# A change to a kernel

A Trainium2 kernel in Tile. Each change is traced through the code before it is run; then its result is given, and at the end why.

## The reference

~~~python
import math
import jax, jax.numpy as jnp
from jax import lax
import numpy as np
D_MODEL = 2048
BATCH = 1
SEQ = 1024
DEPTH = 1
D_MIX = D_MODEL
POOL_WIDTH = D_MIX // 2
SSM_WIDTH = D_MIX - POOL_WIDTH
POOL_WINDOWS = (2, 4, 8, 16)
N_POOL_GROUPS = len(POOL_WINDOWS)
POOL_GROUP = POOL_WIDTH // N_POOL_GROUPS
SSM_GROUP = 16
N_SSM_GROUPS = SSM_WIDTH // SSM_GROUP
SSM_STATE = 64
PLE_DIM = 256
EPS = 1e-6
DT_MIN = 1e-3
DT_MAX = 1e-1
A_RE_MAX = -1e-4
kernel_name = "hybrid_pool_s5_parallel_heads"
def rmsnorm(x, gain):
    x32 = x.astype(jnp.float32)
    y = x32 * lax.rsqrt(jnp.mean(x32 * x32, axis=-1, keepdims=True) + EPS)
    return (y * gain.astype(jnp.float32)).astype(x.dtype)
def pool_mixer(u, w_pool, pool_scale):
    B, L, _ = u.shape
    ug = u.astype(jnp.float32).reshape(B, L, N_POOL_GROUPS, POOL_GROUP)
    t = jnp.arange(L)
    outs = []
    for g, w in enumerate(POOL_WINDOWS):
        v = ug[:, :, g]
        cs = jnp.cumsum(v, axis=1)
        lagged = jnp.pad(cs, ((0, 0), (w, 0), (0, 0)))[:, :L]
        count = jnp.minimum(t + 1, w).astype(jnp.float32)[None, :, None]
        outs.append((cs - lagged) / count - v)
    pooled = jnp.stack(outs, axis=2)
    mixed = jnp.einsum('blgc,gcd->blgd', pooled, w_pool.astype(jnp.float32))
    out = mixed.reshape(B, L, POOL_WIDTH) * pool_scale.astype(jnp.float32)
    return out.astype(u.dtype)
def _scan_combine(e1, e2):
    ar1, ai1, br1, bi1 = e1
    ar2, ai2, br2, bi2 = e2
    ar = ar2 * ar1 - ai2 * ai1
    ai = ar2 * ai1 + ai2 * ar1
    br = ar2 * br1 - ai2 * bi1 + br2
    bi = ar2 * bi1 + ai2 * br1 + bi2
    return (ar, ai, br, bi)
def ssm_mixer(u, a_re, a_im, log_dt, b_re, b_im, c_re, c_im, d_skip, w_glu):
    B, L, _ = u.shape
    f32 = jnp.float32
    u32 = u.astype(f32).reshape(B, L, N_SSM_GROUPS, SSM_GROUP)
    lam_re = jnp.minimum(a_re.astype(f32), A_RE_MAX)
    lam_im = a_im.astype(f32)
    dt = jnp.exp(log_dt.astype(f32))[:, None]
    mag = jnp.exp(lam_re * dt)
    ang = lam_im * dt
    ab_re = mag * jnp.cos(ang)
    ab_im = mag * jnp.sin(ang)
    den = lam_re * lam_re + lam_im * lam_im
    n_re = ab_re - 1.0
    n_im = ab_im
    q_re = (n_re * lam_re + n_im * lam_im) / den
    q_im = (n_im * lam_re - n_re * lam_im) / den
    br = b_re.astype(f32)
    bi = b_im.astype(f32)
    bb_re = q_re[..., None] * br - q_im[..., None] * bi
    bb_im = q_re[..., None] * bi + q_im[..., None] * br
    bu_re = jnp.einsum('blgc,gnc->blgn', u32, bb_re)
    bu_im = jnp.einsum('blgc,gnc->blgn', u32, bb_im)
    shp = (1, L, N_SSM_GROUPS, SSM_STATE)
    a_re_t = jnp.broadcast_to(ab_re[None, None], shp)
    a_im_t = jnp.broadcast_to(ab_im[None, None], shp)
    _, _, s_re, s_im = lax.associative_scan(
        _scan_combine, (a_re_t, a_im_t, bu_re, bu_im), axis=1)
    y = (jnp.einsum('blgn,gcn->blgc', s_re, c_re.astype(f32))
         - jnp.einsum('blgn,gcn->blgc', s_im, c_im.astype(f32))
         + d_skip.astype(f32).reshape(N_SSM_GROUPS, SSM_GROUP) * u32)
    y = y.reshape(B, L, SSM_WIDTH)
    g = jax.nn.gelu(y)
    hg = g @ w_glu.astype(f32)
    out = hg[..., :SSM_WIDTH] * jax.nn.sigmoid(hg[..., SSM_WIDTH:])
    return out.astype(u.dtype)
def setup_inputs(seed: int = 0) -> dict:
    key = jax.random.key(seed)
    ks = jax.random.split(key, 20)
    f32 = jnp.float32
    n = lambda k, shape, s: jax.random.normal(k, shape, f32) * s
    x = jax.random.normal(ks[0], (BATCH, SEQ, D_MODEL), f32)
    p = jax.random.normal(ks[1], (DEPTH, BATCH, SEQ, PLE_DIM), f32)
    norm_gain = 1.0 + n(ks[2], (DEPTH, D_MODEL), 0.02)
    w_in = n(ks[3], (DEPTH, D_MODEL, 2 * D_MIX), D_MODEL ** -0.5)
    w_pool = n(ks[4], (DEPTH, N_POOL_GROUPS, POOL_GROUP, POOL_GROUP), POOL_GROUP ** -0.5)
    pool_scale = 1.0 + n(ks[5], (DEPTH, POOL_WIDTH), 0.02)
    a_re = -0.5 + n(ks[6], (DEPTH, N_SSM_GROUPS, SSM_STATE), 0.01)
    a_im = (math.pi * jnp.arange(SSM_STATE, dtype=f32))[None, None, :] + n(
        ks[7], (DEPTH, N_SSM_GROUPS, SSM_STATE), 0.01)
    log_dt = jax.random.uniform(ks[8], (DEPTH, N_SSM_GROUPS), f32,
                                math.log(DT_MIN), math.log(DT_MAX))
    b_scale = (2.0 * SSM_GROUP) ** -0.5
    b_re = n(ks[9], (DEPTH, N_SSM_GROUPS, SSM_STATE, SSM_GROUP), b_scale)
    b_im = n(ks[10], (DEPTH, N_SSM_GROUPS, SSM_STATE, SSM_GROUP), b_scale)
    c_scale = SSM_STATE ** -0.5
    c_re = n(ks[11], (DEPTH, N_SSM_GROUPS, SSM_GROUP, SSM_STATE), c_scale)
    c_im = n(ks[12], (DEPTH, N_SSM_GROUPS, SSM_GROUP, SSM_STATE), c_scale)
    d_skip = n(ks[13], (DEPTH, SSM_WIDTH), 1.0)
    w_glu = n(ks[14], (DEPTH, SSM_WIDTH, 2 * SSM_WIDTH), SSM_WIDTH ** -0.5)
    w_out = n(ks[15], (DEPTH, D_MIX, D_MODEL), D_MIX ** -0.5)
    w_ple = n(ks[16], (DEPTH, PLE_DIM, D_MODEL), PLE_DIM ** -0.5)
    w_ple_gate = n(ks[17], (DEPTH, D_MODEL, D_MODEL), D_MODEL ** -0.5)
    final_gain = 1.0 + n(ks[18], (D_MODEL,), 0.02)
    return {"x": x, "p": p, "norm_gain": norm_gain, "w_in": w_in, "w_pool": w_pool,
            "pool_scale": pool_scale, "a_re": a_re, "a_im": a_im, "log_dt": log_dt,
            "b_re": b_re, "b_im": b_im, "c_re": c_re, "c_im": c_im, "d_skip": d_skip,
            "w_glu": w_glu, "w_out": w_out, "w_ple": w_ple, "w_ple_gate": w_ple_gate,
            "final_gain": final_gain}
def reference(x, p, norm_gain, w_in, w_pool, pool_scale, a_re, a_im, log_dt, b_re, b_im,
              c_re, c_im, d_skip, w_glu, w_out, w_ple, w_ple_gate, final_gain):
    h = x
    for i in range(DEPTH):
        hn = rmsnorm(h, norm_gain[i])
        proj = hn @ w_in[i]
        pool_in = proj[..., :POOL_WIDTH]
        pool_gate = proj[..., POOL_WIDTH:2 * POOL_WIDTH]
        ssm_in = proj[..., 2 * POOL_WIDTH:2 * POOL_WIDTH + SSM_WIDTH]
        ssm_gate = proj[..., 2 * POOL_WIDTH + SSM_WIDTH:]
        ya = pool_mixer(pool_in, w_pool[i], pool_scale[i]) * jax.nn.silu(pool_gate)
        yb = ssm_mixer(ssm_in, a_re[i], a_im[i], log_dt[i], b_re[i], b_im[i],
                       c_re[i], c_im[i], d_skip[i], w_glu[i]) * jax.nn.silu(ssm_gate)
        h = h + jnp.concatenate([ya, yb], axis=-1) @ w_out[i]
        h = h + (p[i] @ w_ple[i]) * jax.nn.sigmoid(h @ w_ple_gate[i])
    return rmsnorm(h, final_gain)
_drawn_inputs = setup_inputs
def setup_inputs(seed=0):
    import zlib
    import numpy as np
    out = dict(_drawn_inputs(seed))
    spreads = {}
    factors = {'norm_gain': 5.666,
     'pool_scale': 22.026,
     'a_re': 64.0,
     'a_im': 41.92,
     'log_dt': 42.184,
     'b_re': 58.896,
     'b_im': 58.88,
     'c_re': 59.28,
     'c_im': 58.264,
     'final_gain': 8.054,
     'p': 7.946,
     'w_ple': 7.938,
     'w_ple_gate': 8.0}
    for name, (base, spread) in spreads.items():
        noise = np.random.default_rng([zlib.crc32(name.encode()), seed]).standard_normal(out[name].shape)
        drawn = base * np.exp(spread * noise) if base else spread * noise
        out[name] = __import__('jax').numpy.asarray(drawn.astype(out[name].dtype))
    for name, factor in factors.items():
        out[name] = (out[name] * factor).astype(out[name].dtype)
    return out
~~~

## The kernel

This version passes the check below. Parts that the changes do not touch are left out, as marked.

~~~python
from contextlib import ExitStack
import concourse.bass as bass
import concourse.tile as tile
from concourse import mybir
from concourse._compat import with_exitstack
from concourse.masks import make_identity
F32 = mybir.dt.float32
F32R = mybir.dt.float32r
I32 = mybir.dt.int32
AF = mybir.ActivationFunctionType
ALU = mybir.AluOpType
PSUM = bass.MemoryType.PSUM
DRAM = bass.MemoryType.DRAM
P = 128
L = 1024
HT = 512
D = 2048
KD = D // P
W = 1024
# ... lines 20 to 24 left out
NC = L // T
# ... lines 26 to 31 left out
X0, X1, X2 = 4, 6, 12
NW = 6
@with_exitstack
def hybrid_trunk(ctx: ExitStack, tc: tile.TileContext, x, p, norm_gain, w_in, w_pool, pool_scale,
# ... lines 36 to 38 left out
    sp = nc.sync
# ... lines 40 to 60 left out
    dr = ctx.enter_context(tc.tile_pool(name="dr", bufs=1, space=DRAM))
    ctx.enter_context(tc.manual_schedule())
    xT_d = dr.tile([D, L], F32, name="xT_d")
    u_d = dr.tile([W, T, NC], F32, name="u_d")
    g_d = dr.tile([W, T, NC], F32, name="g_d")
    sg_d = dr.tile([W, L], F32, name="sg_d")
    pg_d = dr.tile([W, L], F32, name="pg_d")
    ya_d = dr.tile([W, L], F32, name="ya_d")
    yb_d = dr.tile([W, L], F32, name="yb_d")
    cm_d = dr.tile([5, 4, 4 * P, HT], F32, name="cm_d")
    e_d = dr.tile([3 * HT, L], F32, name="e_d")
    en_d = dr.tile([L, HT], F32, name="en_d")
    ps_d = dr.tile([3 * HT, L], F32, name="ps_d")
    wl_d = dr.tile([D, HT], F32, name="wl_d")
    z_d = dr.tile([3 * HT, L], F32, name="z_d")
    gq_d = dr.tile([W, L], F32, name="gq_d")
# ... lines 77 to 79 left out
    def st(dt=F32, shape=(P, HT), name="st"):
        return st_p.tile(list(shape), dt, tag="st", name=name)
    def slot(name):
        return s_p.tile([P, 2, HT], F32R, tag="S", name=name)
    def aux(name="aux"):
        return aux_p.tile([P, HT], F32, tag="aux", name=name)
    def f(ap):
        return ap.bitcast(F32)
    def tt(eng, o, a, b, op):
        eng.tensor_tensor(out=o, in0=a, in1=b, op=op)
    def ts(eng, o, a, s1, op0, s2=None, op1=None):
        if op1 is None:
            eng.tensor_scalar(out=o, in0=a, scalar1=s1, scalar2=None, op0=op0)
        else:
            eng.tensor_scalar(out=o, in0=a, scalar1=s1, scalar2=s2, op0=op0, op1=op1)
# ... lines 95 to 124 left out
    rstd = cst.tile([P, L], F32, tag="rs", name="rstd")
# ... lines 126 to 128 left out
    steps = []
    def chunk(ap, nk):
        chunks.append({"ap": ap, "nk": nk, "raw": None, "last": None})
        return len(chunks) - 1
    def step(ch, kk, mats, pre=(), post=()):
        chunks[ch]["last"] = len(steps)
        steps.append({"ch": ch, "kk": kk, "mats": mats, "pre": list(pre), "post": list(post),
                      "w": None, "nw": 1, "dur": 1.28 * len(mats)})
    def wide_step(ch, mats, post=()):
        if ch is not None:
            chunks[ch]["last"] = len(steps)
        steps.append({"ch": ch, "kk": None, "mats": mats, "pre": [], "post": list(post),
                      "w": None, "nw": 0 if ch is None else 2, "dur": 0.64 * len(mats)})
    acts = {}
    banks = {}
# ... lines 144 to 149 stand in the diff
        for e in list(late):
            e[0] -= 1
            if e[0] < 0 or every:
                late.remove(e)
                sp.dma_start(out=e[1], in_=e[2])
    def load(c):
        ch = chunks[c]
        ch["raw"] = r_p.tile([P, 4, P], F32, tag="raw", name="raw")
        o = ch["raw"][:, 0:ch["nk"]]
        if len(ch["ap"].shape) == 2:
            o = o.rearrange("p a c -> p (a c)")
        sp.dma_start(out=o, in_=ch["ap"])
    def split(s):
        sd = steps[s]
        if sd["ch"] is None and sd["kk"] is None:
            return
        if sd["kk"] == "s":
# ... lines 167 to 170 left out
            tt(dve, w[1], src, f(w[0]), ALU.subtract)
# ... lines 172 to 180 left out
        tt(dve, w[:, 1], raw, f(w[:, 0]), ALU.subtract)
        sd["w"] = w
    def split_wide(raw):
# ... lines 184 to 186 left out
        tt(dve, lo, raw, f(hi), ALU.subtract)
        return hi, lo
    def run_mats(s):
        sd = steps[s]
        w = sd["w"]
        if sd["kk"] == "s":
            key, new, slab, prod, stop = sd["mats"]
# ... lines 194 to 196 left out
            for kp in range(4):
                a = acts[slab, prod, kp]
                for wi, ai in ((0, 0), (0, 1), (1, 0)):
                    pe.matmul(out=banks[key], lhsT=w[wi][:, kp], rhs=a[:, ai],
# ... lines 201 to 203 left out
        if sd["kk"] is None:
            for key, new, ak, cols, wk, start, stop, *part in sd["mats"]:
                part = part[0] if part else slice(0, HT)
# ... lines 207 to 210 left out
                for j, (ai, b) in enumerate(((0, hi), (0, lo), (1, hi))):
                    pe.matmul(out=banks[key][:, part], lhsT=a[:, ai, cols], rhs=b[:, part],
                              start=start and j == 0, stop=stop and j == 2)
            return
        for key, ks, start, stop in sd["mats"]:
            if start:
                banks[key] = mm_p.tile([P, HT], F32, tag="mm", name="mm")
        for i in range(2):
            for j, (wi, ai) in enumerate(((0, 0), (0, 1), (1, 0))):
# ... lines 220 to 229 left out
                return
            load(c)
            state["load"] += 1
    def emit(s):
        emit_loads()
        emit_stores()
        while (state["split"] <= min(s + SA, len(steps) - 1)
               and sum(d["nw"] for d in steps[s:state["split"] + 1]) <= NW):
            ch = steps[state["split"]]["ch"]
            if ch is not None and ch >= state["load"]:
                emit_loads()
                if ch >= state["load"]:
                    break
            split(state["split"])
            state["split"] += 1
# ... lines 245 to 250 stand in the diff
                    bg.remove(g)
            clock[1] += 2.56
        run_mats(s)
        clock[0] += sd["dur"]
        for fn in sd["post"]:
            fn()
        sd["w"] = None
    def block(wap, ks, halves, akey, bkey, post):
        n = len(ks)
        for c0 in range(0, n, 4):
            nk = min(4, n - c0)
            ch = chunk(wap[:, c0:c0 + nk], nk)
            for kk in range(0, nk, 2):
                k = c0 + kk
                mats = [((bkey, h), [(akey(ks[k + i]), h) for i in range(2)], k == 0, k + 2 == n)
# ... lines 266 to 268 left out
    def mm():
        return mm_p.tile([P, HT], F32, tag="mm", name="mm")
    PRODS = ("11", "12", "s2", "s3", "s1", "s4", "22")
    def unit_load(u, w, ks, c1, c2):
        u["raw"] = q_p.tile([P, 2, 4, 2, 256], F32, tag="Q", name="wq")
        for kh in range(2):
            k0 = ks + 4 * kh
            if c2 == c1 + 256:
                sp.dma_start(out=u["raw"][:, kh].rearrange("p k n c -> p k (n c)"),
                             in_=w[:, k0:k0 + 4, c1:c1 + 512])
            else:
                for n, c in enumerate((c1, c2)):
                    sp.dma_start(out=u["raw"][:, kh, :, n], in_=w[:, k0:k0 + 4, c:c + 256])
    def unit(u, name, slab, post):
        def quad(kh, n):
            return u["raw"][:, kh, :, n]
        def sums(i):
            if i == 2:
                u["t3"] = s_p.tile([P, 4, 256], F32, tag="S", name="t3")
                tt(dve, u["t3"], quad(1, 1), quad(0, 1), ALU.subtract)
            elif i == 3:
                tt(dve, quad(0, 1), quad(0, 1), quad(0, 0), ALU.subtract)
            elif i == 4:
                tt(dve, quad(0, 0), quad(0, 0), u["t3"], ALU.add)
            elif i == 8:
                tt(dve, quad(1, 0), quad(1, 0), quad(0, 0), ALU.subtract)
        wq = {"11": lambda: quad(0, 0), "12": lambda: quad(1, 0), "s2": lambda: quad(0, 0),
              "s3": lambda: u["t3"], "s1": lambda: quad(0, 1), "s4": lambda: quad(1, 1),
              "22": lambda: quad(1, 0)}
        bank = {"11": "a", "12": "f", "s2": "a", "s3": "e", "s1": "a", "s4": "a", "22": "e"}
        new = {"11": mm, "12": mm, "s3": aux}
        s0 = len(steps)
        for i, prod in enumerate(PRODS):
            for b in range(2):
                def src(prod=prod, b=b, i=2 * i + b):
                    sums(i)
                    return wq[prod]()[:, :, b * P:(b + 1) * P]
                steps.append({"ch": None, "kk": "s", "src": src, "pre": [], "w": None, "nw": 2,
                              "mats": ((name, bank[prod], b), new.get(prod), slab, prod, None),
                              "post": [lambda prod=prod, b=b: post(prod, b)], "dur": 2.72})
        return s0
    cmt = {}
    def pair(src, i, h):
        return src[i * P:(i + 1) * P, h * HT:(h + 1) * HT]
    def sums_load(j, src, kp, pr_):
        q = [s_p.tile([P, 2, HT], F32, tag="S", name="cq") for _ in range(2)]
        cmt["q", j, kp] = q
# ... lines 316 to 331 stand in the diff
            i = cm_d[j, int(prod[1]) - 1, kp * P:(kp + 1) * P]
        else:
            i = pair(src, pr_[int(prod[1]) - 1], int(prod[0]) - 1)
        sp.dma_start(out=f(sl[:, 1]), in_=i)
    def comb_split(slab, j, prod, kp):
        sl = cmt.pop((j, prod, kp))
        acts[slab, prod, kp] = sl
        act.copy(out=sl[:, 0], in_=f(sl[:, 1]))
        tt(dve, sl[:, 1], f(sl[:, 1]), f(sl[:, 0]), ALU.subtract)
    xq = {}
    def x_load(h, j, half=None):
        def ld(o, c, n):
            sp.dma_start(out=o, in_=x[h * HT:(h + 1) * HT, c:c + n].rearrange(
                "(t q) c -> q t c", q=P))
        if h and j == 7:
            xq[h, j] = [st(name="xl").rearrange("p (t c) -> p t c", t=4) for _ in range(2)]
# ... lines 348 to 362 left out
    def x_proc(h, j, ds=(0, 1)):
        for d in ds:
            xr = xq[h, j][d]
            k = 2 * j + d
            b = aux()
# ... lines 368 to 374 left out
            stt(sl[:, 1], xt, parT[:, k:k + 1], f(sl[:, 0]), ALU.mult, ALU.subtract)
            store(xT_d[k * P:(k + 1) * P, h * HT:(h + 1) * HT], xt, 2)
    def x_sq(h, j):
        junk = st(name="junk")
        xr = xq.pop((h, j))
# ... lines 380 to 385 left out
        w = xq.pop(("w", h, j))
# ... lines 387 to 398 left out
    def x_rstd_b(h):
        b = aux()
        dg = xq.pop(("dg", h))
# ... lines 402 to 407 left out
    def u_post(mb):
        def post(h):
            o = st(name="u")
            b = banks.pop((("u", mb), h))
            tt(dve, o.rearrange("p (t k) -> p k t", t=T), b.rearrange("p (k t) -> p k t", t=T),
               rs(h).rearrange("p (k t) -> p k t", t=T), ALU.mult)
            store(u_d[mb * P:(mb + 1) * P, :, h * 64:(h + 1) * 64],
# ... lines 415 to 417 left out
    def gate_post(nm, mb, dst):
        def post(h):
            b = banks.pop(((nm, mb), h))
# ... lines 421 to 424 left out
            if h:
                for i in range(2):
                    s, b = held.pop(0)
                    tt(dve, s, s, b, ALU.mult)
                    store(dst[mb * P:(mb + 1) * P, i * HT:(i + 1) * HT], s, 2)
# ... lines 430 to 435 left out
    def u_raw(mb):
        o = xq["u", mb] = st(name="u")
        dve.tensor_copy(out=o.rearrange("p (t k) -> p t k", t=T),
                        in_=banks.pop((("u", mb), 0)).rearrange("p (k t) -> p t k", t=T))
    def u_scale(mb):
        o = xq.pop(("u", mb))
        ov = o.rearrange("p (t k) -> p t k", t=T)
        tt(dve, ov, ov, rs(0).rearrange("p (k t) -> p t k", t=T), ALU.mult)
        store(u_d[mb * P:(mb + 1) * P, :, 0:64], ov)
    NH = 4
    first = {}
    for h in range(2):
        for c0 in range(0, KD, 4):
# ... lines 449 to 455 left out
            for kk, mb in chs:
                k = c0 + kk
                first.setdefault((h, k // 2), len(steps))
                last = k + 2 == KD
                step(*chs[kk, mb], [((("u", mb), h), [(("hn", k), h), (("hn", k + 1), h)],
                                     k == 0, last)],
                     post=[lambda mb=mb, h=h: u_post(mb)(h) if h else u_raw(mb)] if last else ())
    for (h, j), at in first.items():
        at = max(1, at - X1)
        if h or j:
            steps[at]["pre"].append(lambda h=h, j=j: x_proc(h, j))
        steps[at + 1 if h else 3 + 20 * j // 7]["pre"].append(lambda h=h, j=j: x_sq(h, j))
        if h or j >= X0:
            steps[max(1, at - X2)]["pre"].append(lambda h=h, j=j: x_load(h, j))
    for h in range(2):
        at = first[h, 7] - 4
        steps[at]["pre"].append(lambda h=h: x_rstd_a(h))
# ... lines 473 to 479 stand in the diff
    def wait(n):
        for _ in range(n):
            yield
    def both(*gens):
        gens = list(gens)
        while gens:
            gens = [g for g in gens if next(g, "end") != "end"]
            yield
    def ss_prep():
        qa = q_p.tile([P, 4096], F32, tag="Q", name="qa")
        qb = q_p.tile([P, 4096], F32, tag="Q", name="qb")
        PR = qa[:, 0:576].rearrange("p (i g) -> p i g", i=9)
        PI = qa[:, 576:1152].rearrange("p (i g) -> p i g", i=9)
        tmp = qa[:, 1152:2176].rearrange("p (i g) -> p i g", i=16)
        big = qa[:, 2176:3200]
# ... lines 495 to 501 left out
        for j in range(2):
            sp.dma_start(out=nav[:, 0, j], in_=a_re[0])
            sp.dma_start(out=nav[:, 1, j], in_=a_im[0])
        sp.dma_start(out=tmp[:, 0], in_=log_dt[0].partition_broadcast(P))
        nb = qb[0:64, 0:2048].rearrange("g (q c) -> g q c", c=C)
        for r, src in enumerate((b_re, b_im)):
            sp.dma_start(out=qb[0:64, r * 1024:(r + 1) * 1024],
                         in_=src[0].rearrange("g n c -> g (n c)"))
        yield from wait(NAW)
        b = aux()
# ... lines 512 to 514 left out
        LR, LI, DT, MG, AN, K_, R_, E_, S_, CO, QR, QI, X1, X2 = (tmp[:, i] for i in range(1, 15))
        ts(dve, LR, b[:, 0:64], A_RE_MAX, ALU.min)
        dve.tensor_copy(out=LI, in_=b[:, 64:128])
        def exp(o, a):
            ts(pool, R_, a, -87.0, ALU.max, 88.0, ALU.min)
            ts(pool, K_, R_, 1.4426950408889634, ALU.mult, MAGIC, ALU.add)
            ts(pool, K_, K_, MAGIC, ALU.subtract)
# ... lines 522 to 533 left out
        tt(pool, X1, LR, LR, ALU.mult)
        tt(pool, X2, LI, LI, ALU.mult)
        tt(pool, X1, X1, X2, ALU.add)
        exp(DT, tmp[:, 0])
        yield from wait(4)
        for j in range(2):
            b = aux()
# ... lines 541 to 547 left out
            yield
        dve.reciprocal(out=X1, in_=X1)
        tt(pool, X2, LR, DT, ALU.mult)
        exp(MG, X2)
        yield from wait(4)
        tt(pool, AN, LI, DT, ALU.mult)
        ts(pool, K_, AN, 0.15915494309189535, ALU.mult, MAGIC, ALU.add)
        ts(pool, K_, K_, MAGIC, ALU.subtract)
# ... lines 556 to 559 left out
        yield from wait(2)
# ... lines 561 to 572 left out
        tt(pool, QR, QR, X1, ALU.mult)
        tt(pool, QI, PI[:, 7], LR, ALU.mult)
        tt(pool, X2, E_, LI, ALU.mult)
        tt(pool, QI, QI, X2, ALU.subtract)
        tt(pool, QI, QI, X1, ALU.mult)
        for lo, n in ((7, 1), (6, 2), (4, 4)):
# ... lines 579 to 585 left out
            tt(pool, PR[:, dst], PR[:, dst], o1, ALU.subtract)
# ... lines 587 to 596 left out
        tt(pool, AR2, AR2, tA, ALU.subtract)
# ... lines 598 to 604 left out
        ts(pool, X1, QI, sgn[:, 0:1], ALU.mult)
        ts(pool, X2, QR, sgn[:, 1:2], ALU.mult)
        tt(pool, pr["M1"], b1, bc(QR), ALU.mult)
        tt(pool, bt, b2, bc(X1), ALU.mult)
# ... lines 609 to 612 left out
        yield from wait(13)
# ... lines 614 to 616 left out
        yield
# ... lines 618 to 620 left out
        return v[:, i0:i0 + T, g0:g0 + 4].rearrange("p i g -> p g i").unsqueeze(3).to_broadcast(
            [P, 4, T, C])
    def bi4(v, g0):
        return v[:, g0:g0 + 4].unsqueeze(3).to_broadcast([P, 4, C, T])
    def pi4(v, g0):
        return v[:, g0:g0 + 4].unsqueeze(2).to_broadcast([P, 4, C, T])
    def ss_b():
        prev = None
        for g0 in range(0, G + 4, 4):
            cur = None
            if g0 < G:
                m = st(name="m")
                w = st(name="mw")
                mv = m.rearrange("p (g c i) -> p g c i", g=4, i=T)
                wv = w.rearrange("p (g c i) -> p g c i", g=4, i=T)
                tt(dve, mv, bi4(pr["M1"], g0), pi4(pr["PRt"], g0), ALU.mult)
# ... lines 637 to 642 stand in the diff
                for i in range(4):
                    pe.transpose(b[:, i * P:(i + 1) * P], m[:, i * P:(i + 1) * P], ident)
                o = st(name="bo")
# ... lines 646 to 652 stand in the diff
        pool.memset(z[0:1, 0:P], 0.0)
        sp.dma_start(out=K_d[G * C * P:].unsqueeze(0), in_=z[0:1, 0:P])
        cr = c_re[0].rearrange("g c n -> (g c) n")
        ci = c_im[0].rearrange("g c n -> (g c) n")
        prev = None
        for q in range(5):
            cur = None
            if q < 4:
                cn = st(name="cn")
                for j in range(2):
                    rows = slice((2 * q + j) * P, (2 * q + j + 1) * P)
                    for i, s in enumerate((cr, ci, cr)):
                        sp.dma_start(out=cn[:, j * 192 + i * 64:j * 192 + (i + 1) * 64],
                                     in_=s[rows])
                cur = q, cn
            if prev:
                qp, cn = prev
                b = aux()
# ... lines 671 to 680 left out
            yield
            yield
# ... lines 683 to 685 left out
        for g0 in range(0, G + 12, 4):
# ... lines 687 to 696 left out
            if bank:
# ... lines 698 to 705 left out
                for i in range(4):
                    o = K_d[(gp + i) * C * P:(gp + i + 1) * C * P]
                    store(o.rearrange("(c m) -> c m", m=P),
                          ks[i * C:(i + 1) * C, i * P:(i + 1) * P], i // 2)
                del ks
            yield
            if parts:
                gp, hi, lo = parts
                b = aux()
# ... lines 715 to 721 left out
            if made and made[0] % 16 == 0:
# ... lines 723 to 725 left out
                tt(dve, mp[:, :, 1], mq, f(mp[:, :, 0]), ALU.subtract)
            if made:
# ... lines 728 to 730 left out
                tt(dve, lo, m, f(hi), ALU.subtract)
                act.copy(out=o.rearrange("p (g c i) -> p g i c", g=4, i=T),
                         in_=m.rearrange("p (g i c) -> p g i c", g=4, i=T))
                store(L_d[:, gp:gp + 4], o.rearrange("p (g m) -> p g m", g=4))
# ... lines 735 to 737 left out
            yield from wait(LW)
    V = {}
    def u_rows(dst, g0):
        sp.dma_start(out=dst.rearrange("p (g k) -> p g k", g=4),
                     in_=u_d.rearrange("(g c) t k -> (c t) g k", c=C)[:, g0:g0 + 4])
    def ss_v():
# ... lines 744 to 746 left out
        def ld(g0):
            if g0 < G:
                bt = st(name="vb")
                ut = st(name="vu")
                sp.dma_start(out=bt.rearrange("p (g m) -> p g m", g=4), in_=B_d[:, g0:g0 + 4])
# ... lines 752 to 754 left out
        yield
        ld(4)
        yield
        for g0 in range(0, G, 4):
            ld(g0 + 8)
            bt, ut = tiles.pop(g0)
            b = aux()
# ... lines 762 to 776 left out
            yield
# ... lines 778 to 783 left out
        tt(eng, t2.rearrange(a, r=2), sw, ai.rearrange(a, r=2), ALU.mult)
# ... lines 785 to 792 left out
    def ss_scan():
        for j in range(8):
            v = V[j // 4][:, (j % 4) * 16:(j % 4) * 16 + 16]
            bulk(v[:, 1::2], v[:, 0::2])
            yield
            if j % 2:
                yield
        yield
        for k in range(3, NC, 2):
# ... lines 802 to 814 left out
            if k % 4 == 3:
                yield
            if k % 16 == 15:
                yield
        yield
    def ss_y():
        tiles = {}
        def ld(g0):
# ... lines 823 to 826 left out
            sp.dma_start(out=ttl.rearrange("p (g m) -> p g m", g=4),
# ... lines 828 to 830 left out
            sp.dma_start(out=lt.rearrange("p (g m) -> p g m", g=4), in_=L_d[:, g0:g0 + 4])
# ... lines 832 to 862 left out
        yield
        mask_t(0)
        ld(4)
        yield
        shift(0)
        yield
        c0 = 1.5957691216057308
        for g0 in range(0, G, 4):
            lt, ttl, ut, sv = tiles.pop(g0)
            b = aux()
# ... lines 873 to 885 left out
            store(g_d.rearrange("(g c) t k -> (c t) g k", c=C)[:, g0:g0 + 4],
                  q.rearrange("p (g k) -> p g k", g=4))
            del q
            yield
            mask_t(g0 + 4)
            ld(g0 + 8)
            if g0 % 8 == 0:
                yield
    bg_ssm = [1]
    def ssm():
        yield from ss_prep()
        yield from both(ss_b(), ss_l())
        yield
        yield from ss_v()
        y = ss_y()
        for i, _ in enumerate(ss_scan()):
            if i in (31, 34):
                next(y)
            yield
        yield from y
        bg_ssm.clear()
    steps[S0]["pre"].append(lambda: bg.append(ssm()))
    for mb in range(KW):
        block(in_cols(24 + mb), ALLK, (0, 1), hn_key, ("sg", mb), gate_post("sg", mb, sg_d))
    for mb in range(KW):
        block(in_cols(8 + mb), ALLK, (0, 1), hn_key, ("pg", mb), gate_post("pg", mb, pg_d))
    pw_t = {}
    def pool_start(gi):
        pw_t["f", gi] = q_p.tile([P, 4, L], F32, tag="Q", name="pf")
    def v_post(mb):
        def post(h):
            if ("f", mb // 2) not in pw_t:
                pool_start(mb // 2)
            b = banks.pop((("pi", mb), h))
# ... lines 920 to 922 left out
    def pool_win(gi, m):
# ... lines 924 to 929 left out
        while sh < w:
            dst = ft[:, 2 + i % 2]
            tt(dve, dst[:, sh:], src[:, sh:], src[:, :L - sh], ALU.add)
# ... lines 933 to 936 left out
            if sh < w:
                yield
        dst = ft[:, 2 + i % 2]
        tt(dve, dst[:, 0:w], src[:, 0:w], inv[:, 0:w], ALU.mult)
        tt(dve, dst[:, 0:w], dst[:, 0:w], v[:, 0:w], ALU.subtract)
        yield
        for a, b in ((w, HT), (HT, L)):
            stt(dst[:, a:b], src[:, a:b], 1.0 / w, v[:, a:b], ALU.mult, ALU.subtract)
            if b < L:
                yield
        if m == 0:
            pw_t["r", gi] = q_p.tile([P, 2, 2, L], F32R, tag="Q", name="pd")
        o = pw_t["r", gi]
        for h in range(2):
            act.copy(out=o[:, m, 0, h * HT:(h + 1) * HT], in_=dst[:, h * HT:(h + 1) * HT])
            tt(dve, o[:, m, 1, h * HT:(h + 1) * HT], dst[:, h * HT:(h + 1) * HT],
               f(o[:, m, 0, h * HT:(h + 1) * HT]), ALU.subtract)
            acts[("pd", 2 * gi + m), h] = o[:, m, :, h * HT:(h + 1) * HT]
            yield
    pgt = {}
    def pg_load(mb):
        for h in range(2):
            pgt[mb, h] = st(name="pgt")
            sp.dma_start(out=pgt[mb, h], in_=pg_d[mb * P:(mb + 1) * P, h * HT:(h + 1) * HT])
    def ya_post(mb):
        def post(h):
            b = banks.pop((("pm", mb), h))
            g = pgt.pop((mb, h))
            stt(g, b, parT[:, 16 + mb:17 + mb], g, ALU.mult, ALU.mult)
            store(ya_d[mb * P:(mb + 1) * P, h * HT:(h + 1) * HT], g)
        return post
    def in_block(mb, halves=(0, 1)):
# ... lines 969 to 971 left out
    def pool_mm(gi):
        for m in range(2):
# ... lines 974 to 977 left out
            steps[s0 - 1]["pre"].append(lambda mb=mb: pg_load(mb))
# ... lines 979 to 995 left out
    ygt = {}
    def g_load(kp, h):
        for i in range(2):
            t = ygt["r", i] = st(name="gt")
            sp.dma_start(out=t.rearrange("p (t k) -> p t k", t=T),
                         in_=g_d[(kp + 4 * i) * P:(kp + 4 * i + 1) * P, :, h * 64:(h + 1) * 64])
    def g_turn(kp, h):
        assert not bg_ssm
        for i in range(2):
            t = ygt.pop(("r", i)).rearrange("p (t k) -> p t k", t=T)[:, ::-1]
            q = ygt["q", h, i] = st(name="gq")
            act.copy(out=q.rearrange("p (k t) -> p k t", t=T), in_=t.rearrange("p t k -> p k t"))
            if (h, i) != (1, 0):
                store(pair(gq_d, kp + 4 * i, h), q, 0)
        if h:
            s1 = ygt["s1"] = st(name="cs")
            tt(dve, s1, ygt["q", 1, 0], ygt["q", 1, 1], ALU.add)
            del ygt["q", 1, 1]
            return
        s1, a11, a12, a21 = ygt.pop("s1"), *(ygt.pop(("q", *k)) for k in ((0, 0), (0, 1), (1, 0)))
        s2, s4 = (st(name="cs") for _ in range(2))
        tt(dve, s2, s1, a11, ALU.subtract)
        tt(dve, a21, a11, a21, ALU.subtract)
        tt(dve, s4, a12, s2, ALU.subtract)
        for i, t in enumerate((s1, s2, a21, s4)):
            store(cm_d[2, i, kp * P:(kp + 1) * P], t, 1)
    def sg_load(mb, h):
        ygt["sg", mb, h] = st(name="sgt")
        sp.dma_start(out=ygt["sg", mb, h], in_=pair(sg_d, mb, h))
    def glu_post(j):
        def post(prod, b):
            name = ("g", j)
            mb = 2 * j + b
            if prod in ("11", "s2", "s3"):
                k = {"11": ("a", 0, "a"), "s2": ("a", 1, "a"), "s3": ("b", 1, "e")}[prod]
                t = ygt[k[0], mb, k[1]] = st(name="t" + k[0])
                act.copy(out=t, in_=banks[name, k[2], b])
            elif prod == "12":
                t = ygt["a", mb, 0]
                tt(dve, t, banks[name, "f", b], t, ALU.add)
                tt(dve, t, t, ygt.pop(("sg", mb, 0)), ALU.mult)
            elif prod == "s1":
# ... lines 1038 to 1050 stand in the diff
                tt(dve, t, t, ygt.pop(("b", mb, 1)), ALU.mult)
                store(pair(yb_d, mb, 1), t)
        return post
    hl = {}
    def p_load(k, h):
        hl["p", k, h] = st(name="pl")
        sp.dma_start(out=hl["p", k, h].rearrange("q (t c) -> q t c", t=4),
                     in_=p[h * HT:(h + 1) * HT, k * P:(k + 1) * P].rearrange(
                         "(t q) c -> q t c", q=P))
    def p_proc(k, h):
        t = hl.pop(("p", k, h))
        b = aux()
        for i in range(4):
            pe.transpose(b[:, i * P:(i + 1) * P], t[:, i * P:(i + 1) * P], ident)
        sl = slot("p")
        acts[("p", k), h] = sl
        act.copy(out=sl[:, 0], in_=b)
        tt(dve, sl[:, 1], b, f(sl[:, 0]), ALU.subtract)
    def e_post(m):
        def post(h):
            t = st(name="et")
            act.copy(out=t, in_=banks.pop((("em", m), h)))
            store(pair(e_d, m, h), t)
        return post
    def en_post(h, tb):
        t = st(name="et")
        act.copy(out=t, in_=banks.pop(("en", h, tb)))
        store(en_d[h * HT + tb * P:h * HT + (tb + 1) * P], t)
    def tok(tb):
        return slice(tb * P, (tb + 1) * P)
    def p_key(k):
        return ("p", k)
    assert len(steps) == i_last1
    for m in range(12):
        if m == 8:
            pool_mm(1)
        block(w_ple[:, :, m * P:(m + 1) * P], [0, 1], (0, 1), p_key, ("em", m), e_post(m))
# ... lines 1088 to 1094 stand in the diff
        steps[i_last0 - 6 + 3 * i]["pre"].append(lambda i=i: p_load(i % 2, i // 2))
        steps[i_last0 + 1 + 3 * i]["pre"].append(lambda i=i: p_proc(i % 2, i // 2))
    i_glu = len(steps)
    gu = []
    for j in range(4):
        u = {}
        s0 = unit(u, ("g", j), ("g", 0), glu_post(j))
        gu.append((u, s0))
        for b in range(2):
            for at, h in ((1, 0), (7, 1)):
                steps[s0 + at + b]["pre"].append(lambda mb=2 * j + b, h=h: sg_load(mb, h))
    for i, at in enumerate((i_glu - 6, i_glu - 1, gu[1][1] + 2, gu[2][1] + 2)):
        steps[at]["pre"].append(lambda u=gu[i][0], i=i: unit_load(
            u, w_glu, 0, 256 * i, W + 256 * i))
    for i in range(8):
        at = i_g + 5 * i
        steps[at]["pre"].append(lambda i=i: g_load(i // 2, 1 - i % 2))
        steps[at + 3]["pre"].append(lambda i=i: g_turn(i // 2, 1 - i % 2))
    ot = {}
    def o_post(n, cg):
        def post(prod, b):
            name = ("o", n, cg)
            def add(c, h, t):
                pool.dma_start(out=pair(xT_d, 4 * cg + 2 * c + b, h), in_=t, accum_op=ALU.add)
            if n and cg < 3:
                k, c, h, last = {
                    "11": ("a", 0, 0, 0), "12": ("f", 0, 0, 1), "s2": ("a", 0, 1, 0),
                    "s3": ("e", 1, 1, 0), "s1": ("a", 1, 1, 1), "s4": ("a", 1, 0, 1),
                    "22": ("e", 0, 1, 1)}[prod]
                mb = 4 * cg + 2 * c + b
                t = zt["s", mb, h]
                tt(dve, t, banks[name, k, b], t, ALU.add)
                if last:
                    del zt["s", mb, h]
                    store(pair(xT_d, mb, h), t)
                    store(pair(z_d, mb, h), t, 2)
                return
            if prod in ("11", "s2", "s3", "s4"):
                k, c, h = {"11": ("a", 0, 0), "s2": ("a", 0, 1), "s3": ("e", 1, 1),
                           "s4": ("a", 1, 0)}[prod]
                t = ot[c, h, b] = st(name="ot")
                act.copy(out=t, in_=banks[name, k, b])
                if prod == "s4":
                    add(c, h, ot.pop((c, h, b)))
                return
            k, c, h = {"12": ("f", 0, 0), "s1": ("a", 1, 1), "22": ("e", 0, 1)}[prod]
            t = ot.pop((c, h, b))
            tt(dve, t, banks[name, k, b], t, ALU.add)
            add(c, h, t)
        return post
    units = []
    for n in range(2):
        for cg in range(4):
            u = {}
            s0 = unit(u, ("o", n, cg), ("y", n), o_post(n, cg))
            units.append((u, s0))
    i_c = units[0][1]
    zt = {}
    def z_load(src, mb, h, key):
        zt[key, mb, h] = st(name="z" + key)
        sp.dma_start(out=zt[key, mb, h], in_=pair(src, mb, h))
    def gate_out(n, mb, h, t):
        if n == 0:
# ... lines 1158 to 1165 stand in the diff
            k, c, h, first, last = {
                "11": ("a", 0, 0, 1, 0), "12": ("f", 0, 0, 0, 1), "s2": ("a", 0, 1, 1, 0),
                "s3": ("e", 1, 1, 1, 0), "s1": ("a", 1, 1, 0, 1), "s4": ("a", 1, 0, 1, 1),
                "22": ("e", 0, 1, 0, 1)}[prod]
            mb = 4 * cg + 2 * c + b
            if first and n == 0:
                t = zt["s", mb, h] = st(name="zs")
                act.copy(out=t, in_=banks[name, k, b])
            else:
                t = zt["s", mb, h]
                tt(dve, t, banks[name, k, b], t, ALU.add)
            if last:
                gate_out(n, mb, h, zt.pop(("s", mb, h)))
        return post
    for n in range(2):
        for cg in range(3):
# ... lines 1182 to 1184 left out
            if n:
                for at, c, h, key in ((0, 0, 0, "s"), (2, 0, 0, "e"), (4, 0, 1, "s"),
                                      (6, 1, 1, "s"), (8, 1, 1, "e"), (10, 1, 0, "s"),
                                      (11, 1, 0, "e"), (12, 0, 1, "e")):
                    for b in range(2):
                        steps[s0 + at + b - 2]["pre"].append(
                            lambda mb=4 * cg + 2 * c + b, h=h, key=key: z_load(
                                ps_d if key == "s" else e_d, mb, h, key))
    for cg in range(3):
        for at, c, h in ((0, 0, 0), (4, 0, 1), (6, 1, 1), (10, 1, 0)):
            for b in range(2):
                steps[units[4 + cg][1] + at + b - 3]["pre"].append(
                    lambda mb=4 * cg + 2 * c + b, h=h: z_load(xT_d, mb, h, "s"))
    i_d = len(steps)
    for i, (u, s0) in enumerate(units):
        at = (units[i - 1] if i else gu[3])[1] + 2
        ul = ((w_out, 8 * (i // 4), 512 * (i % 4)) if i < 8 else
              (w_ple_gate, 8 * ((i - 8) // 3), 512 * ((i - 8) % 3)))
        steps[at]["pre"].append(lambda u=u, ul=ul: unit_load(u, *ul, ul[2] + 256))
    prs = [(kp, kp + 4) for kp in range(4)]
    srcs = {0: ya_d, 1: yb_d, 2: gq_d, 3: xT_d[0:W], 4: xT_d[W:]}
    for j, s0, d in ((0, gu[1][1], 6), (1, i_c, 7), (3, units[6][1] - 3, 4), (4, units[8][1], 6)):
# ... lines 1207 to 1213 stand in the diff
        for i, prod in enumerate(PRODS):
            for kp in range(4):
                n = 4 * i + kp
                if s0 is not None:
                    at = s0 + 2 * i + 4 + kp // 2
                elif n < 12:
                    at = i_last0 + 5 + n
                else:
# ... lines 1222 to 1228 stand in the diff
    NB = L // P
    GW = HT
    def fg_load():
        t = cst.tile([P, L], F32, tag="rs", name="fg")
        sp.dma_start(out=t, in_=final_gain[0:L].partition_broadcast(P))
        t2 = s_p.tile([P, 2, GW], F32, tag="S", name="fg")
        fin["fg"] = [t[:, 0:GW], t[:, GW:], t2[:, 0], t2[:, 1]]
        for i in range(2):
            sp.dma_start(out=fin["fg"][2 + i],
                         in_=final_gain[L + i * GW:L + (i + 1) * GW].partition_broadcast(P))
    def wl_load(k):
        fin["wl", k] = slot("wl")
        sp.dma_start(out=f(fin["wl", k][:, 1]), in_=wl_d[k * P:(k + 1) * P])
    def wl_split(k):
        sl = fin.pop(("wl", k))
        acts["wl", k] = sl[:, 0], sl[:, 1]
        act.copy(out=sl[:, 0], in_=f(sl[:, 1]))
        tt(dve, sl[:, 1], f(sl[:, 1]), f(sl[:, 0]), ALU.subtract)
    def rows4(src, g, tb):
        return src[4 * g * P:4 * (g + 1) * P, tok(tb)].rearrange("(k q) t -> q k t", q=P)
    def h_load(tb, g):
        fin["h", tb, g] = slot("h")
        sp.dma_start(out=f(fin["h", tb, g][:, 1]).rearrange("p (k t) -> p k t", k=4),
                     in_=rows4(xT_d, g, tb))
    def h_split(tb, g):
        sl = fin.pop(("h", tb, g))
# ... lines 1255 to 1257 left out
        tt(dve, sl[:, 1], f(sl[:, 1]), f(sl[:, 0]), ALU.subtract)
    def zn_load(tb, g):
# ... lines 1260 to 1264 left out
        sp.dma_start(out=fin["z", tb, g].rearrange("p (k t) -> p k t", k=4),
                     in_=rows4(xT_d if g == 3 else z_d, g, tb))
    def en_load(tb):
        fin["en", tb] = st(name="en")
        sp.dma_start(out=fin["en", tb], in_=en_d[tok(tb)])
# ... lines 1270 to 1275 left out
    def z_turn(tb, g):
        z = fin.pop(("z", tb, g))
        b = aux("bk")
# ... lines 1279 to 1284 left out
        tt(dve, nat(tb)[:, g * GW:(g + 1) * GW], b, fin["fg"][g], ALU.mult)
    def join(tb, part=slice(0, GW)):
        if part.start == 0:
            fin["s", tb] = st(name="sig")
        s = fin["s", tb][:, part]
        act.activation(out=s, in_=banks.pop(("dg", tb, part.start))[:, part], func=AF.Sigmoid)
        tt(dve, s, s, fin["en", tb][:, part], ALU.mult)
        o = nat(tb)[:, 3 * GW + part.start:3 * GW + part.stop]
        tt(dve, o, fin["hb", tb][:, part], s, ALU.add)
        c = 3 + part.start // 256
        act.activation(out=s, in_=o, func=AF.Square, accum_out=sq_of(tb)[:, c:c + 1])
    def final(tb):
# ... lines 1297 to 1301 left out
        o = n[:, 3 * GW:]
        stt(o, o, r, fin["fg"][3], ALU.mult, ALU.mult)
        act.activation(out=n[:, 0:2 * GW], in_=n[:, 0:2 * GW], func=AF.Identity, scale=r)
        o = n[:, 2 * GW:3 * GW]
        ts(dve, o, o, r, ALU.mult)
        store(out[tok(tb)], n)
    def last_part(i):
        tb = NB - 1
        join(tb, slice(i * 256, (i + 1) * 256))
        n = nat(tb)
        r = o4[:, 1, 3:4]
        if i == 0:
            dve.tensor_reduce(out=r, in_=sq_of(tb)[:, 0:4], axis=mybir.AxisListType.X, op=ALU.add)
            ts(dve, r, r, 1.0 / D, ALU.mult, EPS, ALU.add)
            return
        stt(r, sq_of(tb)[:, 4:5], 1.0 / D, r, ALU.mult, ALU.add)
        tt(pool, r, r, mhalf[:, 0:1], ALU.pow)
        for c in (2, 0, 1, 3):
            o = n[:, c * GW:(c + 1) * GW]
            if c == 2:
                ts(dve, o, o, r, ALU.mult)
            elif c == 3:
# ... lines 1324 to 1330 stand in the diff
        for part in ([slice(0, HT)] if tb < NB - 1 else [slice(0, 256), slice(256, HT)]):
            for c0 in range(0, KD, 4):
                wide_step(None, [(("dg", tb, part.start), mm, ("h", tb, c0 + i), slice(0, P),
                                  ("wl", c0 + i), c0 + i == 0, c0 + i == KD - 1, part)
                                 for i in range(4)])
            steps[-1]["post"].append((lambda tb=tb: join(tb)) if tb < NB - 1 else
                                     (lambda i=part.start // 256: last_part(i)))
    s_l = units[-1][1]
    for k in range(KD):
        at = s_l + 4 + 2 * (k // 4) + k % 4 // 2
        steps[at]["pre"].append(lambda k=k: wl_load(k))
        steps[at + 3]["pre"].append(lambda k=k: wl_split(k))
        steps[i_wl + 2 * k]["pre"].append(lambda k=k: sp.dma_start(
            out=wl_d[k * P:(k + 1) * P], in_=w_ple_gate[:, k, 3 * GW:]))
    steps[s_l - 8]["pre"].append(fg_load)
    for tb in range(NB):
        for g in range(4):
            at = s_l + 2 + g // 2 if tb == 0 else i_t[0] + g - 1 if tb == 1 else i_t[tb - 2] + g
            steps[at]["pre"].append(lambda tb=tb, g=g: h_load(tb, g))
            at = max(at + 3, i_t[tb - 1] + g) if tb else s_l + 6 + g
            steps[at]["pre"].append(lambda tb=tb, g=g: h_split(tb, g))
# ... lines 1352 to 1357 left out
            if tb == 0 and g != 2:
                steps[s_l + 8 + 2 * ((g + 1) % 4)]["pre"].append(lambda g=g: zn_load(0, g))
            else:
                steps[at - 3]["pre"].append(lambda tb=tb, g=g: zn_load(tb, g))
            steps[at]["pre"].append(lambda tb=tb, g=g: z_turn(tb, g))
        steps[i_t[tb]]["pre"].append(lambda tb=tb: en_load(tb))
        if tb < NB - 1:
            steps[i_t[tb + 1] + 2]["pre"].append(lambda tb=tb: final(tb))
# ... lines 1366 to 1370 left out
    sp.dma_start(out=par, in_=norm_gain[0].rearrange("(k p) -> k p", p=P))
# ... lines 1372 to 1375 left out
    sp.dma_start(out=dsk, in_=d_skip[0].rearrange("(k p) -> k p", p=64))
    sp.dma_start(out=psc, in_=pool_scale[0].rearrange("(k p) -> k p", p=P))
    for j in range(2, X0):
        x_load(0, j)
    b0 = aux()
# ... lines 1381 to 1386 left out
    def rest():
        b0 = aux()
# ... lines 1389 to 1392 left out
        b1 = aux()
# ... lines 1394 to 1397 left out
    steps[8]["pre"].append(rest)
# ... lines 1399 to 1405 left out
def kernel(**inputs):
# ... lines 1407 to 1418 left out
    for i, (shape, dtype) in enumerate(_OUTS):
# ... lines 1420 to 1426 left out
~~~

## The check

Each version is built for the chip and then run in the instruction-level simulator with its race detector on. The run must end, and the outputs must be finite and agree with the reference within bounds. A version can fail by a data race, a semaphore race, a deadlock, NaN or inf, wrong values, a read of memory that it has not written, or a refusal by the build. The simulator fills memory that was never written with NaN and refuses most reads of bytes that still belong to an earlier tile. Tile gives a tile its slot at its first write; tiles of one tag take their slots in the order in which the code first writes them, while other ready work may be reordered; a deadlock over slots is found when the kernel is built.

## Change 1, to the kernel above

~~~diff
--- before.py
+++ after.py
@@ -144,6 +144,7 @@
     bg = []
     clock = [0.0, 0.0]
     late = []
+    next_step = []
     def store(o, i, n=1):
         late.append([n, o, i])
     def emit_stores(every=False):
@@ -245,6 +246,9 @@
         sd = steps[s]
         for fn in sd["pre"]:
             fn()
+        for fn in next_step:
+            fn()
+        next_step.clear()
         while clock[1] <= clock[0]:
             for g in list(bg):
                 if next(g, "end") == "end":
@@ -316,16 +320,22 @@
         for h in range(2):
             for i in range(2):
                 sp.dma_start(out=q[h][:, i], in_=pair(src, pr_[i], h))
-    def sums_make(j, kp):
-        q = cmt.pop(("q", j, kp))
-        a11, a12, a21, a22 = q[0][:, 0], q[0][:, 1], q[1][:, 0], q[1][:, 1]
-        s1 = st(name="cs")
-        tt(dve, s1, a21, a22, ALU.add)
-        tt(dve, a21, a11, a21, ALU.subtract)
+    def sums_make(j, kp, part):
+        def out(i, t):
+            store(cm_d[j, i, kp * P:(kp + 1) * P], t, 2)
+        if part == 0:
+            q = cmt["q", j, kp]
+            s1 = cmt["s1", j, kp] = st(name="cs")
+            tt(dve, s1, q[1][:, 0], q[1][:, 1], ALU.add)
+            tt(dve, q[1][:, 0], q[0][:, 0], q[1][:, 0], ALU.subtract)
+            out(2, q[1][:, 0])
+            return
+        q, s1 = cmt.pop(("q", j, kp)), cmt.pop(("s1", j, kp))
+        a11, a12 = q[0][:, 0], q[0][:, 1]
         tt(dve, a11, s1, a11, ALU.subtract)
         tt(dve, a12, a12, a11, ALU.subtract)
-        for i, t in enumerate((s1, a11, a21, a12)):
-            store(cm_d[j, i, kp * P:(kp + 1) * P], t, 2)
+        for i, t in ((0, s1), (1, a11), (3, a12)):
+            out(i, t)
     def comb_load(j, src, prod, kp, pr_):
         sl = cmt[j, prod, kp] = slot("cb")
         if prod[0] == "s":
@@ -473,7 +483,7 @@
         steps[at + (2 if h else 3)]["pre"].append(lambda h=h: x_rstd_d(h))
         steps[at + (4 if h else 6)]["pre"].append(lambda h=h: x_rstd_b(h))
     for mb in range(NH):
-        steps[max(first[1, 0], first[0, 7] - X1 + 8) + mb]["pre"].append(lambda mb=mb: u_scale(mb))
+        steps[max(first[1, 0], first[0, 7] - X1 + 8) + 4 * mb]["pre"].append(lambda mb=mb: u_scale(mb))
     for mb in range(NH, KW):
         block(in_cols(16 + mb), ALLK, (0, 1), hn_key, ("u", mb), u_post(mb))
     pr = {}
@@ -637,6 +647,7 @@
                 tt(dve, wv, bi4(pr["M2"], g0), pi4(pr["PIt"], g0), ALU.mult)
                 tt(dve, m, m, w, ALU.subtract)
                 cur = g0, m
+            yield
             if prev:
                 gp, m = prev
                 b = aux()
@@ -646,7 +657,6 @@
                 act.copy(out=o, in_=b)
                 store(B_d[:, gp:gp + 4], o.rearrange("p (g m) -> p g m", g=4))
             prev = cur
-            yield
             yield
     def ss_l():
         z = st(name="z")
@@ -1038,13 +1048,15 @@
                 t = ygt["b", mb, 1]
                 tt(dve, t, banks[name, "a", b], t, ALU.add)
                 act.activation(out=t, in_=t, func=AF.Sigmoid)
-                tt(dve, t, t, ygt.pop(("sg", mb, 1)), ALU.mult)
+                next_step.append(lambda: tt(dve, t, t, ygt.pop(("sg", mb, 1)), ALU.mult))
             elif prod == "s4":
                 s = st(name="sb")
                 act.activation(out=s, in_=banks[name, "a", b], func=AF.Sigmoid)
-                t = ygt.pop(("a", mb, 0))
-                tt(dve, t, t, s, ALU.mult)
-                store(pair(yb_d, mb, 0), t)
+                def gated():
+                    t = ygt.pop(("a", mb, 0))
+                    tt(dve, t, t, s, ALU.mult)
+                    store(pair(yb_d, mb, 0), t)
+                next_step.append(gated)
             elif prod == "22":
                 t = ygt.pop(("a", mb, 1))
                 tt(dve, t, banks[name, "e", b], t, ALU.add)
@@ -1088,7 +1100,7 @@
     for h in range(2):
         for k in range(2):
             wide_step(chunk(w_ple[:, k, 3 * HT:], 4),
-                      [(("en", h, tb), mm, (("p", k), h), tok(tb), None, k == 0, k == 1)
+                      [(("en", h, tb), aux if tb // 2 else mm, (("p", k), h), tok(tb), None, k == 0, k == 1)
                        for tb in range(4)],
                       post=[lambda tb=tb, h=h: en_post(h, tb) for tb in range(4)] if k else ())
     for i in range(4):
@@ -1158,8 +1170,10 @@
             store(pair(ps_d, mb, h), t)
             return
         act.activation(out=t, in_=t, func=AF.Sigmoid)
-        tt(dve, t, t, zt.pop(("e", mb, h)), ALU.mult)
-        pool.dma_start(out=pair(z_d, mb, h), in_=t, accum_op=ALU.add)
+        def gated():
+            tt(dve, t, t, zt.pop(("e", mb, h)), ALU.mult)
+            pool.dma_start(out=pair(z_d, mb, h), in_=t, accum_op=ALU.add)
+        next_step.append(gated)
     def n_post(n, cg):
         def post(prod, b):
             name = ("n", n, cg)
@@ -1207,7 +1221,9 @@
         for kp in range(4):
             at = s0 + 4 + d * kp
             steps[at]["pre"].append(lambda j=j, kp=kp: sums_load(j, srcs[j], kp, prs[kp]))
-            steps[at + 5]["pre"].append(lambda j=j, kp=kp: sums_make(j, kp))
+            for part in range(2):
+                steps[at + 5 + part]["pre"].append(
+                    lambda j=j, kp=kp, part=part: sums_make(j, kp, part))
     slabs = {0: ("y", 0), 1: ("y", 1), 2: ("g", 0), 3: ("h", 0), 4: ("h", 1)}
     for j, s0 in ((0, gu[3][1]), (1, units[3][1]), (2, None), (3, units[7][1]),
                   (4, units[10][1])):
@@ -1222,7 +1238,7 @@
                     at = i_last1 + 2 + (n - 12)
                 steps[at - 2]["pre"].append(lambda j=j, prod=prod, kp=kp: comb_load(
                     j, srcs[j], prod, kp, prs[kp]))
-                steps[at + (j == 2)]["pre"].append(lambda j=j, prod=prod, kp=kp: comb_split(
+                steps[at + 3]["pre"].append(lambda j=j, prod=prod, kp=kp: comb_split(
                     slabs[j], j, prod, kp))
     fin = {}
     o4 = cst.tile([P, 2, 4], F32, name="o4")
@@ -1324,7 +1340,8 @@
                 stt(o, o, r, fin["fg"][3], ALU.mult, ALU.mult)
             else:
                 act.activation(out=o, in_=o, func=AF.Identity, scale=r)
-            sp.dma_start(out=out[L - P:, c * GW:(c + 1) * GW], in_=o)
+            q = act if c < 2 else sp
+            q.dma_start(out=out[L - P:, c * GW:(c + 1) * GW], in_=o)
     i_t = []
     for tb in range(NB):
         i_t.append(len(steps))
~~~

### Trace

1. The hunks, in order.
 - `next_step`: a list of deferred calls, run in `emit` after `pre`.
 - `sums_make`: split into part 0 (cm_d row 2) and part 1 (rows 0, 1, 3). It uses tags "S" and "st" and `store(..., 2)`.
 - `u_scale`: spaced 4 steps apart instead of 1.
 - `ss_b`: one yield moved ahead of the transposes.
 - `glu_post`: the multiplies of "s1" and "s4" and the yb_d store are deferred.
 - "en" matmuls: tb 2 and 3 go to `aux` banks.
 - `gate_out`: the multiply and the accumulating DMA into z_d are deferred.
 - Scheduling: `sums_make` at `at + 5 + part`.
 - `comb_split` at `at + 3`, formerly `at` or `at + 1`.
 - `last_part`: the output DMAs for c = 0 and 1 move to the ACT queue.

2. `next_step` and its closures. Could a deferred call capture a changed `t` or `mb`? Each `post(prod, b)` call has its own locals, and `gate_out` binds its `t` as an argument, so no later trip rebinds them. Could the last call be lost? The last producer is "22", b = 1 of `units[-1]`, at step s_l+13. Wide steps follow from `i_t[0]`, so `next_step` is drained there. Both concerns close.

3. `glu_post` order. In a unit starting at s0, "s1" runs at s0+8 and s0+9, so its multiply falls in s0+9 and s0+10. "22", which pops `("b", mb, 1)`, runs at s0+12 and s0+13, after it. "s4" at s0+11 defers to s0+12; its store is appended there with n = 1 and goes out at s0+14. For the last unit that step is i_c. The first yb_d read is `sums_load(1, ...)` at i_c+4. Ordered.

4. `gate_out`. The last h = 0 block of z_d group 2 comes from "s4", b = 1 at s_l+11, so its accumulating DMA moves to s_l+12, after that step's `pre`. The tb = 0, g = 2 read is `zn_load` at `at - 3`, and that `at` is set in lines left out. Groups 0 and 1 belong to units that ended earlier. Open for g = 2 only, with no finding from the printed lines.

5. `sums_make` data. Part 0 uses the original a21, a22 and a11: s1 = a21 + a22, then a21 = a11 − a21. Part 1 overwrites a11 with s1 − a11 and a12 with a12 − a11. The arithmetic and the row numbers (0 s1, 1 a11, 2 a21, 3 a12) agree with the removed loop. Values hold.

6. When do part 1's stores leave? `store` appends `[n, o, i]`; `emit_stores` runs at the head of each `emit`, does `e[0] -= 1` and issues when `e[0] < 0`. With n = 2 appended in `pre` of step m, the counts are 1 at m+1, 0 at m+2, −1 at m+3. So the DMA is traced at the head of m+3. Formerly m = at+5 for all four rows, issued at at+8. Now row 2 goes at at+8 and rows 0, 1, 3 at at+9. Does every `comb_load` of an "s" product still come later?

7. j = 0: s0 = gu[1], d = 6, kp = 3 gives at = gu1+22 and part 1's stores at gu1+31. `comb_load` is at `s0 + 2 * i + 4 + kp // 2 - 2` with s0 = gu[3] = gu1+28. For "s2" (i = 2), kp = 3, that is gu1+35. Later, fine. The first trip, kp = 0, has stores at gu1+13 and its read at gu1+34.

8. j = 1: kp = 3 has at = i_c+25 and stores at i_c+34. The reads start from units[3] = i_c+42. Fine. j = 4: s0 = U8, kp = 3 has at = U8+22 and stores at U8+31. units[10] is U8+28, and "s2", kp = 3 reads at U8+35. Fine.

9. j = 3: s0 = units[6] − 3, d = 4. Let U6 = units[6][1]; a unit has 7 products × 2 = 14 steps, and units 6 and 7 are built consecutively, so units[7] = U6+14.
 - kp = 0: at = U6+1, stores at U6+10; "s2" read at U6+14+4+4+0−2 = U6+20.
 - kp = 2: at = U6+9, stores at U6+18; "s2" read at U6+21.
 - kp = 3: at = U6−3+4+12 = U6+13. Part 0 runs at U6+18, part 1 at U6+19. Part 1's stores are traced at U6+22.
 - "s2", kp = 3 read: at = U6+14+4+4+1 = U6+23, so `comb_load` is in `pre` of U6+21.

10. Which row does that read take? `i = cm_d[j, int(prod[1]) - 1, kp * P:(kp + 1) * P]` gives cm_d[3, 1, 384:512] for "s2". Row 1 is a11, stored by part 1. So the load is traced at U6+21 and the store at U6+22: the load comes one step before its producer. In the old code all rows were issued at the head of U6+21, just ahead of that step's `pre`, so the margin was zero and the added step consumes it.

11. Does anything else close it? Could Tile's dependency tracking restore the order? It records accesses in the order the code makes them, so a load traced before the write receives no wait on it; the later store merely waits behind the load. Both are also `sp.dma_start` under `manual_schedule`. Did anything write those bytes earlier? The printed cm_d writers are `g_turn` (j = 2) and `sums_make` with its own j and kp, each pair once, so cm_d[3, 1, 384:512] has no earlier writer. "s3" with kp = 3 takes row 2 at U6+23, after U6+21; "s1" takes row 0 at U6+27; "s4" takes row 3 at U6+29. Only one 128 × 512 block is affected.

12. Remaining places. The `comb_split` shift keeps splits ahead of their use: for j = 0, split at gu3+2i+7+kp//2 against use at gu3+14+2i. The tags "S", "st" and "aux" have their buffer counts in lines left out, so longer slot lifetimes, and the two extra aux banks held by "en", cannot be counted. `u_scale` keeps its operands until called. An ACT-queue DMA of an SBUF slice is legal; the Trainium skill's DMA page says DMAs issued from ACT are HWDGE, the same as from SP. The `ss_b` yield leaves its data flow unchanged.

13. Weighing. The certain fault is the load of cm_d[3, 1, 384:512] at U6+21 ahead of its only store at U6+22, on every schedule, because trace order fixes it. The block is DRAM never written at that moment, which the simulator fills with NaN; `comb_split` would then carry it into the ("h", 0) operand. The first event is the read of unwritten memory, with NaN as its consequence. Slot pressure is only a possibility. The forecast is a failure by that read.

Verdict before the run: it reads memory that it has not written, or goes out of bounds (chance of passing: 5 in 100).

### Result

The version produced NaN or inf.

~~~text
NonfiniteError: cm_d_90 has 65536 nan elements, 100%
~~~

## Trying a fix

Step 10 found it: `cm_d[3, 1, 384:512]` is loaded at U6+21, stored at U6+22. The message's 65536 nan elements equal that one 128 × 512 block. Part 1's stores need a delay of 1, restoring issue at U6+21, ahead of `pre`.

~~~diff
--- before.py
+++ after.py
@@ -323,5 +323,5 @@
     def sums_make(j, kp, part):
         def out(i, t):
-            store(cm_d[j, i, kp * P:(kp + 1) * P], t, 2)
+            store(cm_d[j, i, kp * P:(kp + 1) * P], t, 2 - part)
         if part == 0:
             q = cmt["q", j, kp]
~~~

Part 1, traced at `at + 6` with delay 1, now issues at `at + 8`, as all rows did before the change, so the last "s2" load follows its store. Slots are released no later than in the failing build. A hidden second fault remains possible: the deferred accumulation into `z_d` against the first g = 2 `zn_load`, whose step rests on left-out lines. That lowers the chance somewhat. Chance of passing: 85 in 100.

The patched version passed the check.

The pass confirms the order: at U6+21 the stores are issued ahead of the "s2" load. The patched version was not run on a chip. The patch cures the fault and keeps `sums_make` split for every stream. It gives up one step of store delay in part 1 for all four j, though only j = 3, kp = 3 needed it, and the margin is zero again. By the counts of steps 7 to 9, no other stream or trip of `sums_make` loads a block before its store.

## Why change 1 failed

The rule comes from the code: the issue step of a deferred store must not come after the step that loads its block. At an equal step the store still comes first, because `emit` calls `emit_stores()` ahead of `pre`. That zero margin protected the load before the change. A chip would be harmed: the load, placed before the store, would take leftover HBM bytes into the `("h", 0)` operand; not run.

The trace in hindsight. The cause was reached; steps 9 and 10 decided it, and their numbers recount correctly.

Step 11 is false in two numbers: '"s1" takes row 0 at U6+27' should be U6+14+8+4+1−2 = U6+25, and '"s4" takes row 3 at U6+29' should be U6+27. Both still follow the stores at U6+22, so one block alone is affected.

Step 13 put "The first event is the read of unwritten memory, with NaN as its consequence"; the checker reported `NonfiniteError` on the loaded block, so the verdict named another kind of failure for the same fault.

Steps 4 and 12 rested on left-out lines. The patched version keeps those edits and passes, which settles them together for the simulator: z_d group 2, slot and bank counts, the ACT queue. No second fault showed.

To carry over. When work that feeds a delayed store is moved to a later step, count the issue step for every stream and trip (a store appended in `pre` of step m with delay n goes out at m + n + 1), and compare it with the step of the first load of the same block; the stream with the least margin decides, here j = 3, which starts only 17 steps before `units[7]`.
